# A change to a kernel

A Trainium2 kernel in Tile. Each change is traced through the code before it is run; then its result is given, and at the end why.

## The inputs

From the reference program:

~~~python
D_MODEL = 1024
BATCH = 1
SEQ = 256
DEPTH = 2
GRID_W = 64
CTX_LEN = 256
EPS = 1e-6
N_DIR = 2
D_CONV = D_MODEL // 4
D_MLSTM = D_MODEL // 2
D_LRU = D_MODEL // 4
D_MIX = D_CONV + D_MLSTM + D_LRU
CONV_WIDTH = 31
MLSTM_HEADS = 4
MLSTM_HD = D_MLSTM // MLSTM_HEADS
MLSTM_CHUNK = 128
LRU_HEADS = 4
LRU_BW = D_LRU // LRU_HEADS
LRU_CONV_WIDTH = 4
LRU_C = 8.0
SPLITS = (D_CONV, D_CONV, D_MLSTM, D_MLSTM, D_MLSTM, D_MLSTM,
          N_DIR * MLSTM_HEADS, N_DIR * MLSTM_HEADS, D_LRU, D_LRU)
IN_COLS = sum(SPLITS)
N_GROUPS = 4
EXPERTS_PER_GROUP = 4
N_EXPERTS = N_GROUPS * EXPERTS_PER_GROUP
TOP_K = 2
D_EXPERT = 512
kernel_name = 'hybrid_conv_mlstm_rglru_hmoe_dit'
~~~

The reference program's inputs, by name, type and shape:

~~~text
x: float32 [1, 256, 1024]
c: float32 [1, 1024]
ctx: float32 [1, 256, 1024]
c_ctx: float32 [1024]
w_mod: float32 [2, 1024, 6144]
b_mod: float32 [2, 6144]
norm1_g: float32 [2, 1024]
norm2_g: float32 [2, 1024]
w_in: float32 [2, 1024, 3088]
conv_w: float32 [2, 31, 256]
conv_b: float32 [2, 256]
conv_ln_g: float32 [2, 256]
conv_ln_b: float32 [2, 256]
mlstm_b_i: float32 [2, 2, 4]
mlstm_b_f: float32 [2, 2, 4]
mlstm_norm_g: float32 [2, 512]
lru_conv_w: float32 [2, 2, 4, 256]
lru_conv_b: float32 [2, 2, 256]
lru_w_a: float32 [2, 2, 4, 64, 64]
lru_b_a: float32 [2, 2, 256]
lru_w_x: float32 [2, 2, 4, 64, 64]
lru_b_x: float32 [2, 2, 256]
lru_lambda: float32 [2, 2, 256]
w_out: float32 [2, 1024, 1024]
w_rg: float32 [2, 1024, 4]
b_rg: float32 [2, 4]
w_re: float32 [2, 1024, 16]
b_re: float32 [2, 16]
w_gate: float32 [2, 16, 1024, 512]
w_up: float32 [2, 16, 1024, 512]
w_down: float32 [2, 16, 512, 1024]
final_g: float32 [1024]
~~~

## The kernel

This version passes the check below. Parts that the changes do not touch are left out, as marked.

~~~python
from contextlib import ExitStack
import concourse.bass as bass
import concourse.tile as tile
from concourse import mybir
from concourse._compat import with_exitstack
F32 = mybir.dt.float32
F32R = mybir.dt.float32r
I32 = mybir.dt.int32
AF = mybir.ActivationFunctionType
OP = mybir.AluOpType
AX = mybir.AxisListType
P = 128
D = 1024
KC = 8
NE = 16
EPS = 1e-6
BIG = 1e30
DH = 128
NTAP = 31
C_IDENT, C_MB0, C_MB1, C_TRI0, C_TRI1, C_STRICT, C_IOTA = [128 * i for i in range(7)]
C_MISC = 128 * 7
NCONST = C_MISC + 32
RING = 7
OVER = 6
RING2 = (1, 1)
ORDER = [4 * g + j for j in range(4) for g in (0, 2, 1, 3)]
@with_exitstack
def hybrid_kernel(ctx, tc, x, c, cx, c_ctx, w_mod, b_mod, norm1_g, norm2_g, w_in, conv_w, conv_b, conv_ln_g,
                  conv_ln_b, mlstm_b_i, mlstm_b_f, mlstm_norm_g, lru_conv_w, lru_conv_b, lru_w_a, lru_b_a,
                  lru_w_x, lru_b_x, lru_lambda, w_out, w_rg, b_rg, w_re, b_re, w_gate, w_up, w_down, final_g,
                  consts, out, dbg=None):
    nc = tc.nc
    V, S, G, T = nc.vector, nc.scalar, nc.gpsimd, nc.tensor
    keep = ctx.enter_context(tc.tile_pool(name="keep", bufs=1))
    ring = ctx.enter_context(tc.tile_pool(name="ring", bufs=RING))
    dram = ctx.enter_context(tc.tile_pool(name="dram", bufs=1, space=bass.MemoryType.DRAM))
    box = {}
    def show(name, ap):
        if dbg is not None and name in dbg:
            nc.sync.dma_start(dbg[name], ap)
    Yd = dram.tile([NE, P, D], F32, name="Yd", tag="Yd")
    cnt = [0]
    def bank(shape=(P, 512)):
        cnt[0] += 1
        return box["ps"].tile(list(shape), F32, tag="ps", name=f"ps{cnt[0]}", bufs=box["nps"])
    def kt(shape, dt=F32, name=None, tag=None, bufs=1):
        return keep.tile(list(shape), dt, name=name, tag=tag or name, bufs=bufs)
    blob = kt([P, NCONST], name="blob")
    nc.scalar.dma_start(blob[:, 0:P], consts[:, 0:P])
    ident = blob[:, C_IDENT:C_IDENT + P]
    maskb = [blob[:, C_MB0:C_MB0 + P], blob[:, C_MB1:C_MB1 + P]]
    tri = [blob[:, C_TRI0:C_TRI0 + P], blob[:, C_TRI1:C_TRI1 + P]]
# ... lines 53 to 58 left out
    def halves(a):
        return a[0].rearrange("(i p) d -> p i d", p=P)
    def hload(a, name, tag, pool=None):
        t = (pool or keep).tile([P, 2, D], F32, name=name, tag=tag, bufs=1)
        nc.sync.dma_start(t, halves(a))
        return t
    def pair(tag, name, dt=F32):
        return [kt([P, 4, 512], dt, name=f"{name}{h}", tag=f"{tag}{h}") for h in "ab"]
    ones = kt([P, P], name="ones")
    V.memset(ones, 1.0)
    def rows(a, s, **kw):
        return a.rearrange(s, **kw)
    r1 = "l (k p) -> (l k) p"
    r2 = "l d (k p) -> (l d k) p"
    groups = [
# ... lines 74 to 77 left out
        [("bm1", rows(b_mod[1], "(k p) -> k p", p=P)), ("ba", rows(lru_b_a, r2, p=P)),
         ("bx", rows(lru_b_x, r2, p=P)), ("lam", rows(lru_lambda, r2, p=P)),
         ("lcw", rows(lru_conv_w, "l d j (k p) -> (l d j k) p", p=P))],
        [("cw", rows(conv_w, "l j (k p) -> (l j k) p", p=P))],
    ]
    col = {}
    rtall = kt([P, 4, P], name="rtall", tag="uLa")
    rts = []
    for gi, grp in enumerate(groups):
        rt = rtall[:, gi]
        o = 0
        for name, ap in grp:
# ... lines 90 to 92 left out
            o += n
        rts.append((rt, o))
        if gi == 1:
            nc.scalar.dma_start(blob[:, P:], consts[:, P:])
    def columns(gi):
        rt, o = rts[gi]
        pc = kt([P, o], name=f"pc{gi}")
        ps = bank()
        T.transpose(ps[:, :o], rt[:o, :], ident[:o, :o])
        V.tensor_copy(pc, ps[:, :o])
        for name, _ in groups[gi]:
            _, o0, n = col[name]
            col[name] = pc[:, o0:o0 + n]
    cS = kt([P, KC, 32], name="cS")
    V.memset(cS, 0.0)
    cwh = kt([P, 2 * NTAP * 2], name="cwh")
# ... lines 109 to 111 left out
    def first_columns():
        columns(0)
        S.activation(cS[:, :, 0], col["c"], AF.Silu)
        S.activation(cS[:, :, 1], col["cc"], AF.Silu)
    def other_columns():
        for gi in (1, 2, 3):
            columns(gi)
        V.tensor_scalar(cwh, col["cw"], 0.5, None, op0=OP.mult)
        for name, t in halfs.items():
            V.tensor_scalar(t, col[name], 0.5, None, op0=OP.mult)
# ... lines 122 to 124 left out
        V.tensor_scalar(lt, lam, -1.0, 0.0, op0=OP.mult, op1=OP.max)
        V.scalar_tensor_tensor(lsp, lam, -1.0, lam, op0=OP.mult, op1=OP.min)
        S.activation(lsp, lsp, AF.Exp)
        S.activation(lsp, lsp, AF.Ln, bias=onec)
        V.tensor_tensor(lsp, lsp, lt, op=OP.add)
        V.tensor_scalar(scol, lsp, -4.0, None, op0=OP.mult)
        V.tensor_scalar(snh, lsp, 2.0, None, op0=OP.mult)
    bif, brt = [], []
    for l in range(2):
        t = kt([P, 16], name=f"bif{l}")
        nc.scalar.dma_start(t[:, 0:8], mlstm_b_i[l].rearrange("d h -> (d h)").partition_broadcast(P))
        nc.scalar.dma_start(t[:, 8:16], mlstm_b_f[l].rearrange("d h -> (d h)").partition_broadcast(P))
        bif.append(t)
        t = kt([P, 20], name=f"brt{l}")
        nc.scalar.dma_start(t[:, 0:4], b_rg[l].partition_broadcast(P))
        nc.scalar.dma_start(t[:, 4:20], b_re[l].partition_broadcast(P))
        brt.append(t)
    modc = [kt([P, 48, 2], name=f"modc{l}") for l in range(2)]
    s1 = [kt([P, KC, 2], name=f"s1_{l}") for l in range(2)]
    s2 = [kt([P, KC, 2], name=f"s2_{l}") for l in range(2)]
    wn = [0]
    def wtile(src, shape, pool=None):
        wn[0] += 1
        t = (pool or ring).tile(list(shape), F32, tag="w", name=f"w{wn[0]}")
        nc.sync.dma_start(t, src)
        return t
    def split(eng, hi, lo, raw):
        S.copy(hi, raw)
        eng.tensor_tensor(lo, raw, hi.bitcast(F32), op=OP.subtract)
    def wsplit(w, a):
        raw = wcols(w, a)
        wn[0] += 1
        hi, lo = [ring.tile([P, KC, 256], F32R, tag="w", name=f"w{wn[0]}{p}") for p in "hl"]
        for hf in range(2):
            sl = slice(4 * hf, 4 * hf + 4)
            split((V, G)[hf], hi[:, sl], lo[:, sl], raw[:, sl])
        return hi, lo
    def wcols(w, a, n=256):
        return wtile(w[:, a:a + n].rearrange("(k p) f -> p k f", p=P), [P, KC, n])
    def mod_mm(l, q, tmp):
        ps = bank()
        for hf in range(2):
            w = wcols(w_mod[l], q * 512 + hf * 256)
            for k in range(KC):
                j = k % 4
                T.matmul(ps[32 * j:32 * j + 32, hf * 256:hf * 256 + 256], cS[:, k, :], w[:, k, :],
                         start=(k < 4), stop=(k >= 4))
        mp = tmp.tile([P, 512], F32, tag="t2", name=f"mp{l}_{q}")
        S.copy(mp, ps)
        return mp
    def mod_fin(l, q, mp):
        ps2 = bank([P, 4, P])
        for f in range(4):
            T.transpose(ps2[:, f, :], mp[:, f * P:f * P + P], ident)
        mc = modc[l][:, 4 * q:4 * q + 4, :]
        V.tensor_reduce(mc, ps2.rearrange("p f (j m) -> p f m j", m=32)[:, :, 0:2, :], axis=AX.X, op=OP.add)
        b = col[f"bm{l}"][:, 4 * q:4 * q + 4]
        V.tensor_tensor(mc, mc, b.unsqueeze(2).to_broadcast([P, 4, 2]), op=OP.add)
    def mod_pair(l, q, tmp):
        mod_fin(l, q, mod_mm(l, q, tmp))
    def mod_scale(dst, l, ch, g):
        for m in range(2):
            V.scalar_tensor_tensor(dst[l][:, :, m], modc[l][:, 8 * ch:8 * ch + 8, m], 1.0,
                                   col[g][:, 8 * l:8 * l + 8], op0=OP.add, op1=OP.mult)
    def gate_rows(l, ch, pool, tag, ms, bufs=1):
        g = {}
        for m in ms:
            t = pool.tile([P, D], F32, tag=tag, name=f"gr{l}_{ch}_{m}", bufs=bufs)
            for hf in range(2):
                ps = bank()
                for f in range(4):
                    k = 8 * ch + 4 * hf + f
                    T.transpose(ps[:, f * P:f * P + P], modc[l][:, k, m:m + 1].to_broadcast([P, P]), ident)
                S.copy(t[:, hf * 512:hf * 512 + 512], ps)
            g[m] = t
        return g
    def rstd_of(src, tmp, tag="t4"):
        cnt[0] += 1
        ss = tmp.tile([P, 4], F32, tag="sm", name=f"ss{cnt[0]}")
        junk = tmp.tile([P, D], F32, tag=tag, name=f"jk{cnt[0]}")
        S.activation(junk, src, AF.Square, accum_out=ss[:, 0:1])
        V.tensor_scalar(ss[:, 1:2], ss[:, 0:1], 1.0 / D, EPS, op0=OP.mult, op1=OP.add)
        G.tensor_tensor(ss[:, 2:3], ss[:, 1:2], mhalf[:, 0:1], op=OP.pow)
        return ss[:, 2:3], junk
    def norm_nat(h, tmp, tag="t4"):
        xs = []
        for i in range(2):
            r, xn = rstd_of(h[:, i, :], tmp, tag)
            V.tensor_scalar(xn, h[:, i, :], r, None, op0=OP.mult)
            xs.append(xn)
        return xs
    def norm_T(xs, m, l, sc, ch, dst, lo, c0, perm, tmp):
        for kp in range(4):
            ps = bank([P, 2, 2, P])
            for kk in range(2):
                k = 2 * kp + kk
                for i in range(2):
                    T.transpose(ps[:, kk, i, :], xs[i][:, k * P:k * P + P], ident)
            k2 = slice(2 * (kp % 2), 2 * (kp % 2) + 2)
            d = dst[kp // 2][:, k2, c0:c0 + 256]
            if lo is None:
                raw = d
            else:
                cnt[0] += 1
                raw = tmp.tile([P, 2, 256], F32, "t2", f"un{cnt[0]}")
            for kk in range(2):
                k = 2 * kp + kk
                o = raw[:, kk]
                src = ps[:, kk].rearrange("p i t -> p (i t)")
                if perm:
                    o = o.rearrange("p (w r) -> p r w", r=4)
                    src = src.rearrange("p (r w) -> p r w", r=4)
                if kk == 0:
                    S.activation(o, src, AF.Identity, bias=modc[l][:, 8 * ch + k, m:m + 1],
                                 scale=sc[l][:, k, m:m + 1])
                else:
                    V.tensor_scalar(o, src, sc[l][:, k, m:m + 1], modc[l][:, 8 * ch + k, m:m + 1],
                                    op0=OP.mult, op1=OP.add)
            if lo is not None:
                split(V, d, lo[kp // 2][:, k2, c0:c0 + 256], raw)
    def thin1(w, srcs, nt, tmp, name):
        ps = bank()
        n = nt * P
        for si, src in enumerate(srcs):
            for k in range(KC):
                j = k % 4
                T.matmul(ps[32 * j:32 * j + 32, :n], w[:, k, :], src[k // 4][:, k % 4, :n],
                         start=(si == 0 and k < 4), stop=(si == len(srcs) - 1 and k >= 4))
        sb = tmp.tile([P, 512], F32, tag="t2", name=f"{name}s")
        S.copy(sb[:, :n], ps[:, :n])
        return sb
    def thin2(sb, nt):
        ps2 = bank([P, 4, P])
        for i in range(nt):
            T.transpose(ps2[:, i, :], sb[:, i * P:i * P + P], ident)
        return ps2.rearrange("p i (j m) -> p i m j", m=32)[:, 0:nt]
    def mixer(l, hs, fill):
        last = l == 1
        nseq = 1 if last else 2
        NO = 256 * nseq
        nto = 2 * nseq
        with tc.tile_pool(name=f"mx{l}", bufs=1, reuse_waits="tile") as mx, \
                tc.tile_pool(name=f"mp{l}", bufs=1, space=bass.MemoryType.PSUM, reuse_waits="tile") as mps:
            box["ps"], box["nps"] = mps, 8
            NB = {"t2": 4, "t4": 4, "q4": 6, "sm": 4}
            class tmp:
                @staticmethod
                def tile(shape, dt, tag, name, bufs=None):
                    return mx.tile(list(shape), dt, tag=tag, name=name, bufs=bufs or NB[tag])
            def t4(name, shape):
                return tmp.tile(shape, F32, "t4", f"{name}{l}")
            def q4(name, shape):
                return tmp.tile(shape, F32, "q4", f"{name}{l}")
            def t2(name, shape=(P, 512)):
                return tmp.tile(shape, F32, "t2", f"{name}{l}")
            def sm(name, shape, dt=F32, tag=None):
                return mx.tile(list(shape), dt, name=f"{name}{l}", tag=tag or name)
            def pump(n=1):
                for _ in range(n):
                    late = box.pop("late", None)
                    if fill:
                        box["late"] = fill.pop(0)(tmp)
                    if late:
                        late()
# ... lines 289 to 304 left out
            def U(u, k):
                return u[k // 4][:, k % 4, :]
            def zT(w, c0, n):
                ps = bank()
                hi, lo = w
                j = 0
                for a, b in ((hi, uh), (lo, uh), (hi, ul)):
                    for k in range(KC):
                        T.matmul(ps[:, :n], a[:, k, c0:c0 + P], U(b, k)[:, :n], start=(j == 0), stop=(j == 3 * KC - 1))
                        j += 1
                return ps
            def znat(ws, i):
                ps = bank()
                for hp, (hi, lo) in enumerate(ws):
                    j = 0
                    for a, b in ((hi, uh), (lo, uh), (hi, ul)):
                        for k in range(KC):
                            T.matmul(ps[:, 256 * hp:256 * hp + 256], U(b, k)[:, i * P:i * P + P], a[:, k, :],
                                     start=(j == 0), stop=(j == 3 * KC - 1))
                            j += 1
                return ps
# ... lines 326 to 338 left out
            AB = sm("AB", [P, 4, 64])
# ... lines 340 to 345 left out
            LT = sm("LT", [64, 4])
# ... lines 347 to 354 left out
            def gates1():
                gt["s"] = thin1(w16, [[t.bitcast(F32) for t in u] for u in (uh, ul)], 4, tmp, f"g{l}")
            def gates2():
                pg = thin2(gt["s"], 4)
                V.tensor_reduce(ig, pg[:, :, 0:16, :], axis=AX.X, op=OP.add)
                V.tensor_tensor(ig, ig, bif[l][:, None, :].to_broadcast([P, 4, 16]), op=OP.add)
                V.tensor_scalar(fm, ig[:, :, 8:16], 0.0, None, op0=OP.min)
                V.scalar_tensor_tensor(fe, ig[:, :, 8:16], -1.0, ig[:, :, 8:16], op0=OP.mult, op1=OP.min)
                S.activation(fe, fe, AF.Exp)
                S.activation(fe, fe, AF.Ln, bias=onec)
                for d in range(2):
                    V.tensor_tensor(Lf[:, :, 32 * d:32 * d + 4], fm[:, :, 4 * d:4 * d + 4],
                                    fe[:, :, 4 * d:4 * d + 4], op=OP.subtract)
# ... lines 368 to 381 left out
            def gates4():
                AT = t2("AT", (64, 4, P))
# ... lines 384 to 387 left out
                MT = t2("MT", (64, 4, P))
# ... lines 389 to 400 left out
            def gates5():
                pmn = bank([P, 4, 64])
                for i in range(4):
                    T.transpose(pmn[:, i, :], gt["MT"][:, i, :], ident[:64, :64])
                for d in range(2):
                    V.tensor_copy(Mn[:, :, 4 * d:4 * d + 4], pmn[:, :, 32 * d:32 * d + 4])
                V.tensor_tensor(emt, Mn, Bn, op=OP.add)
                S.activation(emt, emt, AF.Exp, scale=-1.0)
# ... lines 409 to 503 left out
            def st_tile(i):
                pS = bank([P, 4, P])
                for hd in range(4):
                    T.matmul(pS[:, hd, :], kT[:, hd, i * P:i * P + P], qT[:, hd, i * P:i * P + P],
                             start=True, stop=True)
                STs[i] = tmp.tile([P, 4, P], F32, "st", f"st{l}_{i}", 2)
                S.copy(STs[i], pS)
# ... lines 511 to 517 left out
            def chunk_a(n):
# ... lines 519 to 521 left out
                for d in range(2):
# ... lines 523 to 525 left out
                    for hd in range(4):
                        T.transpose(pM[:, hd, :], Mn[:, i, 4 * d + hd:4 * d + hd + 1].to_broadcast([P, P]), ident)
                    e = P - 1 if d == 0 else 0
                    nx = tmp.tile([P, 16], F32, "nx", f"nx{l}_{n}_{d}", 6)
# ... lines 530 to 533 left out
                    if n < 3:
# ... lines 535 to 542 left out
                        for hd in range(4):
                            T.transpose(pk[:, hd, :], kT[:, hd, i * P:i * P + P], ident)
                        for hd in range(4):
                            S.activation(kw[:, hd, :], pk[:, hd, :], AF.Copy, scale=nx[:, 8 + hd:9 + hd])
                    if outp:
                        X = X2_[:, d]
# ... lines 549 to 560 left out
            def chunk_b(n):
                for d in range(2):
                    i, outp, nx, kw, X, qs = ch_[n, d]
                    Cd = Cs[d]
                    if outp:
                        dn = tmp.tile([P, 8], F32, "dn", f"dn{l}_{n}_{d}", 4)
                        nums = []
                        for hp in range(2):
# ... lines 569 to 574 left out
                            V.tensor_copy(dn[:, 2 * hp:2 * hp + 2], pN[:, :, 128])
                            nums.append(pN)
                    if n < 3:
                        for hp in range(2):
# ... lines 579 to 601 left out
            if l == 0:
                z = q4("zero", [P, D])
                G.memset(z, 0.0)
                for e in range(0, NE, 2):
                    for ee in range(2):
                        nc.sync.dma_start(Yd[e + ee, 64:P, :], z[64 * ee:64 * ee + 64, :])
            wvs = [wsplit(w_in[l], 1536 + 256 * hp) for hp in range(2)]
            def v_tile(i):
                ps = znat(wvs, i)
                S.copy(va[:, i, :, 0:P], ps.rearrange("p (h e) -> p h e", h=4))
# ... lines 612 to 618 left out
            v_tile(3)
            pump()
            chunk_b(0)
            v_tile(0)
# ... lines 623 to 626 left out
            v_tile(1)
            pump()
            xnat = t4("xnat", [P, nto, 256])
            bst = sm("bst", [P, 4, 6])
            bag = sm("bag", [P, 4, 4])
            def ln_in():
                for i in range(nto):
                    ps = bank([P, 2, P])
                    for ch in range(2):
                        T.transpose(ps[:, ch, :], acc[:, ch].rearrange("p s t -> p (s t)")[:, i * P:i * P + P], ident)
                    flat = ps.rearrange("p c e -> p (c e)")
                    V.bn_stats(bst[:, i, :], flat)
                    V.bn_aggr(bag[:, i, 0:2], bst[:, i, :])
                    V.tensor_scalar(bag[:, i, 2:3], bag[:, i, 1:2], EPS, None, op0=OP.add)
                    G.tensor_tensor(bag[:, i, 3:4], bag[:, i, 2:3], mhalf[:, 0:1], op=OP.pow)
                    V.tensor_scalar(xnat[:, i, :], flat, bag[:, i, 0:1], bag[:, i, 3:4], op0=OP.subtract, op1=OP.mult)
            def unperm(t, *src):
                if last:
                    return (t.rearrange("p (r w) -> p w r", r=4),
                            *(a.rearrange("p (w r) -> p w r", r=4) for a in src))
                return (t, *src)
            def ln_out():
                for ch in range(2):
                    ps = bank()
                    for i in range(nto):
                        T.transpose(ps[:, i * P:i * P + P], xnat[:, i, ch * P:ch * P + P], ident)
                    ci = slice(2 * l + ch, 2 * l + ch + 1)
                    y, th = t2(f"y{ch}"), t2(f"th{ch}")
                    S.activation(th[:, :NO], ps[:, :NO], AF.Tanh, scale=halfs["lg"][:, ci], bias=halfs["lb"][:, ci])
                    S.activation(y[:, :NO], ps[:, :NO], AF.Identity, scale=halfs["lg"][:, ci], bias=halfs["lb"][:, ci])
                    m = t2(f"mc{ch}")
                    o, a, b = unperm(m[:, :NO], th[:, :NO], y[:, :NO])
                    V.scalar_tensor_tensor(o, a, 1.0, b, op0=OP.add, op1=OP.mult)
# ... lines 660 to 663 left out
            def lru_gate(ch):
                ps = zT(wgl, ch * P, NO)
                g1, g2 = t2(f"g1{ch}"), t2(f"g2{ch}")
                S.copy(g1[:, :NO], ps[:, :NO])
                G.tensor_tensor(g2[:, :NO], g1[:, :NO], g1[:, :NO], op=OP.mult)
                G.tensor_tensor(g2[:, :NO], g2[:, :NO], g1[:, :NO], op=OP.mult)
                V.scalar_tensor_tensor(g2[:, :NO], g2[:, :NO], 0.044715, g1[:, :NO], op0=OP.mult, op1=OP.add)
                S.activation(g2[:, :NO], g2[:, :NO], AF.Tanh, scale=0.7978845608028654)
                V.scalar_tensor_tensor(g1[:, :NO], g2[:, :NO], 1.0, g1[:, :NO], op0=OP.add, op1=OP.mult)
                m = t2(f"ml{ch}")
                o, a, b = unperm(m[:, :NO], rh[:, ch, :], g1[:, :NO])
                V.scalar_tensor_tensor(o, a, 0.5, b, op0=OP.mult, op1=OP.mult)
                split(V, mixOh[:, 2 + ch, :], mixOl[:, 2 + ch, :], m[:, :NO])
# ... lines 677 to 683 left out
            def o_tile(i):
                ps = znat(wos, i)
                ogs[i] = og = t2(f"og{i}")
                S.activation(og, ps, AF.Tanh, scale=0.5)
                V.scalar_tensor_tensor(og, og, 1.0, ngh, op0=OP.add, op1=OP.mult)
            def fin_a(i):
                mst = tmp.tile([P, 4, 6], F32, "mst", f"mst{l}_{i}", 2)
                mag = tmp.tile([P, 4, 4], F32, "mag", f"mag{l}_{i}", 2)
# ... lines 692 to 701 left out
            def fin_b(i):
                ps = bank([P, 4, P])
                for hd in range(4):
                    T.transpose(ps[:, hd, :], hacc[:, i, hd * P:hd * P + P], ident)
                if last:
                    hi, lo = (m.rearrange("p h (r w) -> p h w r", r=4)[:, :, 32 * i:32 * i + 32, :]
                              for m in (mixM[0], mixM[1]))
                    src = ps.rearrange("p h (w r) -> p h w r", r=4)
                    for hd in range(4):
                        split(V, hi[:, hd], lo[:, hd], src[:, hd])
                else:
                    split(V, mixM[0][:, i], mixM[1][:, i], ps)
# ... lines 714 to 718 left out
            else:
                mixM[0] = sm("mixMh", [P, nto, 4, P], F32R, tag="C")
                mixM[1] = kt([P, nto, 4, P], F32R, name=f"mixMl{l}", tag="hl")
            ot = (0, 1) if last else (2, 3, 0, 1)
            for n, i in enumerate(ot):
                o_tile(i)
                fin_a(i)
                if n == 0:
                    ln_out()
                if n > 0:
                    fin_b(ot[n - 1])
            pump(100)
            mod_scale(s2, l, 4, "n2")
            fin_b(ot[-1])
# ... lines 733 to 735 left out
            def MX(p, k, i):
                if 2 <= k < 6:
                    return mixM[p][:, k - 2, i * P:i * P + P] if last else mixM[p][:, i, k - 2, :]
                return (mixOh, mixOl)[p][:, k % 4, i * P:i * P + P]
            def w_o(qd, ip):
# ... lines 741 to 744 left out
                for i in range(2):
                    j = 0
                    for a, p in ((hi, 0), (lo, 0), (hi, 1)):
                        for k in kord:
                            T.matmul(ps[:, i, :], MX(p, k, 2 * ip + i), a[:, k, :], start=(j == 0),
                                     stop=(j == 3 * KC - 1))
                            j += 1
                yt = t2(f"yt{qd}{ip}", (P, 2, 256))
                V.tensor_tensor(yt, ps, gr[ip][:, None, 256 * qd:256 * qd + 256].to_broadcast([P, 2, 256]),
                                op=OP.mult)
# ... lines 755 to 760 left out
            else:
                hs = [hload(x, "hl", "uLa"), hload(cx, "hc", "uLb")]
                for qd, ip in ((0, 1), (1, 1), (0, 0), (1, 0), (2, 1), (2, 0), (3, 1), (3, 0)):
                    w_o(qd, ip)
            for m, h in enumerate(hs):
                show(f"h{m}_a{l}", h)
        return hs
    def moe(l, hs, fill):
        last = l == 1
        NT = 2 if last else 4
        NTOK = NT * P
        with tc.tile_pool(name=f"mo{l}", bufs=1, reuse_waits="tile") as mo, \
                tc.tile_pool(name=f"op{l}", bufs=1, space=bass.MemoryType.PSUM, reuse_waits="tile") as ops:
            box["ps"], box["nps"] = ops, 6
            NB = {"t2": 3, "t4": 2, "gr": NT // 2, "sm": 4, "t8": 2}
            def mt(name, shape, dt=F32, tag=None, bufs=1):
                return mo.tile(list(shape), dt, name=f"{name}{l}", tag=tag or name, bufs=bufs)
            class tmp:
                @staticmethod
                def tile(shape, dt, tag, name, bufs=None):
                    return mo.tile(list(shape), dt, tag=tag, name=name, bufs=bufs or NB[tag])
            ne = [-1]
            slots = ["r"] * RING + ["m"] * RING2[l] + (["hl", "uTa", "uTb"], ["uLa", "uLb", "uTa", "uTb"])[l]
            def ewt(src, shape):
                wn[0] += 1
                ne[0] += 1
                kind = slots[ne[0] % len(slots)]
                if kind == "r":
                    t = ring.tile(list(shape), F32, tag="w", name=f"w{wn[0]}")
                elif kind == "m":
                    t = mo.tile(list(shape), F32, tag="w2", name=f"w{wn[0]}", bufs=RING2[l])
                else:
                    t = kt(shape, name=f"w{wn[0]}", tag=kind)
                nc.sync.dma_start(t, src)
                return t
            vT = pair("uT", f"vT{l}")
            for mm in range(NT // 2 - 1, -1, -1):
                norm_T(norm_nat(hs[mm], tmp, ("t4", "gr")[mm]), mm, l, s2, 3, vT, None, 256 * mm, False, tmp)
            pl = thin2(thin1(box["wr"], [vT], NT, tmp, f"r{l}"), NT)
            lg = mt("lg", [P, NT, 20])
            V.tensor_reduce(lg, pl[:, :, 0:20, :], axis=AX.X, op=OP.add)
            V.tensor_tensor(lg, lg, brt[l][:, None, :].to_broadcast([P, NT, 20]), op=OP.add)
            d4 = desc4[:, None, :].to_broadcast([P, NT, 4])
            def bc(t, n=4):
                return t.unsqueeze(2).to_broadcast([P, NT, n])
            m4 = [mt(f"m4_{j}", [P, NT, 4]) for j in range(6)]
            m1 = [mt(f"m1_{j}", [P, NT]) for j in range(8)]
            def first_max(src, oh, mx_):
                V.tensor_reduce(mx_, src, axis=AX.X, op=OP.max)
                V.tensor_tensor(oh, src, bc(mx_), op=OP.is_ge)
                V.tensor_tensor(oh, oh, d4, op=OP.mult)
                V.tensor_reduce(m1[7], oh, axis=AX.X, op=OP.max)
                V.tensor_tensor(oh, oh, bc(m1[7]), op=OP.is_equal)
# ... lines 814 to 817 left out
            V.tensor_reduce(m1[1], eg, axis=AX.X, op=OP.add)
            e16 = mt("e16", [P, NT, 4, 4])
            for i in range(NT):
                V.tensor_tensor(e16[:, i], lg[:, i, 4:20].rearrange("p (g j) -> p g j", g=4),
# ... lines 822 to 833 left out
            V.tensor_tensor(w2, w1, m1[4], op=OP.mult)
            A1 = mt("A1", [P, NT, 4, 4])
            A2 = mt("A2", [P, NT, 4, 4])
            for i in range(NT):
                for A, oh in ((A1, oh1), (A2, oh2)):
# ... lines 839 to 841 left out
            AA = mt("AA", [P, NT, NE])
            V.tensor_tensor(AA, A1, A2, op=OP.add)
            vh = mt("vh", [P, NT, D], F32R)
            vl = mt("vl", [P, NT, D], F32R)
            for i in range(NT):
                for hf in range(2):
                    ps = bank()
                    for f in range(4):
                        T.transpose(ps[:, f * P:f * P + P], vT[hf][:, f, i * P:i * P + P], ident)
                    sl = slice(512 * hf, 512 * hf + 512)
                    S.copy(vh[:, i, sl], ps)
                    V.tensor_tensor(vl[:, i, sl], ps, vh[:, i, sl].bitcast(F32), op=OP.subtract)
            AAf = AA.rearrange("p i e -> p (i e)")
            pp = bank([P, 2, NT, NE])
            T.matmul(pp[:, 0].rearrange("p i e -> p (i e)"), strict, AAf, start=True, stop=True)
            T.matmul(pp[:, 1].rearrange("p i e -> p (i e)"), ones, AAf, start=True, stop=True)
            run = mt("run", [P, NT, NE])
            pos = mt("pos", [P, NT, NE])
            V.tensor_copy(run[:, 0, :], pp[:, 1, 0, :])
            for i in range(1, NT):
                V.tensor_tensor(run[:, i, :], run[:, i - 1, :], pp[:, 1, i, :], op=OP.add)
            V.tensor_copy(pos[:, 0, :], pp[:, 0, 0, :])
            V.tensor_tensor(pos[:, 1:, :], run[:, 0:NT - 1, :], pp[:, 0, 1:, :], op=OP.add)
            pm1 = mt("pm1", [P, NT, NE])
            V.scalar_tensor_tensor(pm1, pos, 1.0, AA, op0=OP.add, op1=OP.mult)
            cnti = mt("cnti", [P, NE + 1], I32)
            cntf = mt("cntf", [P, NE + 1])
            V.tensor_copy(cntf[:, 0:NE], run[:, NT - 1, :])
            V.tensor_reduce(cntf[:, NE:NE + 1], cntf[:, 0:NE], axis=AX.X, op=OP.max)
            V.tensor_copy(cnti, cntf)
            fits = mt("fits", [P, NT, NE])
            V.tensor_scalar(fits, pos, float(P) - 0.5, None, op0=OP.is_lt)
            row = mt("row", [P, NT, NE])
            V.tensor_tensor(row, pos, fits, op=OP.mult)
            V.tensor_tensor(row, row, ebase[:, None, :].to_broadcast([P, NT, NE]), op=OP.add)
            rowf = mt("rowf", [P, 2, NT])
            rowi = mt("rowi", [P, 2, NT], I32)
            wsel = mt("wsel", [P, 2, NT])
            Wt = mt("Wt", [P, NT, NE])
            wtmp = mt("wtmp", [P, NT, NE])
            for cc, (A, w) in enumerate(((A1, w1), (A2, w2))):
                V.tensor_tensor(wtmp, A, row, op=OP.mult)
                V.tensor_reduce(rowf[:, cc, :], wtmp, axis=AX.X, op=OP.add)
                V.tensor_tensor(wtmp, A, bc(w, NE), op=OP.mult)
                if cc == 0:
                    V.tensor_copy(Wt, wtmp)
# ... lines 888 to 894 left out
            X2 = ops.tile([P, 512], F32, name=f"X2_{l}", tag="X2")
            Y2 = ops.tile([P, 512], F32, name=f"Y2_{l}", tag="Y2")
# ... lines 897 to 899 left out
            def onehot(pr):
                P2 = tmp.tile([P, NT, 256], F32R, "t4", f"P2_{l}_{pr}")
                for j in range(2):
                    e = ORDER[2 * pr + j]
                    for i in range(NT):
                        V.tensor_scalar(P2[:, i, j * P:j * P + P], iota1, pm1[:, i, e:e + 1], None, op0=OP.is_equal)
                XT = tmp.tile([P, KC, 256], F32, "t8", f"XT{l}_{pr}")
                st[pr] = XT, P2
            def gather(pr, cp):
                XT, P2 = st[pr]
                ps = bank([P, 2, 256])
                for cc in range(2):
                    k = 2 * cp + cc
                    n = 0
                    for i in range(NT):
                        for v in (vh, vl):
                            T.matmul(ps[:, cc, :], v[:, i, k * P:k * P + P], P2[:, i, :], start=(n == 0),
                                     stop=(n == 2 * NT - 1))
                            n += 1
                if cp % 2 == 0:
                    S.copy(XT[:, 2 * cp:2 * cp + 2, :], ps)
                else:
                    V.tensor_copy(XT[:, 2 * cp:2 * cp + 2, :], ps)
            def load_w(e):
                ws = [None] * 4
                for hf in range(2):
                    for g, w in enumerate((w_gate, w_up)):
                        ws[2 * g + hf] = ewt(w[l, e, 512 * hf:512 * hf + 512, :].rearrange("(k p) f -> p k f", p=P),
                                             [P, 4, 512])
                for hf in range(2):
                    ws.append(ewt(w_down[l, e, 256 * hf:256 * hf + 256, :].rearrange("(k p) f -> p k f", p=P),
                                  [P, 2, D]))
                return ws
            def gu(x, b, ps, ws):
                XT = st[x // 2][0]
                c0 = (x % 2) * P + (0, 64, 96)[b]
                w, q = (64, 512) if b == 0 else (32, 256)
                o0 = 256 if b == 2 else 0
                for k in range(KC):
                    for t in range(P // w):
                        g, f0 = (t, 0) if b == 0 else (t // 2, 256 * (t % 2))
                        T.matmul(ps[w * t:w * t + w, o0:o0 + q], XT[:, k, c0:c0 + w],
                                 ws[2 * g + k // 4][:, k % 4, f0:f0 + q], start=(k == 0), stop=(k == KC - 1))
            def evac(x, b, ps):
                gs = tmp.tile([P, 512], F32, "t2", f"gs{l}_{x}_{b}")
                S.copy(gs, ps)
                return gs
            def act(x, b, gs):
                pt = bank([P, 4, P])
                for f in range(4):
                    T.transpose(pt[:, f, :], gs[:, f * P:f * P + P], ident)
                sg = tmp.tile([P, 4, 64], F32, "sg", f"sg{l}_{x}_{b}", 2)
                hT = tmp.tile([P, 4, 64], F32, "hT", f"hT{l}_{x}_{b}", 3)
                S.activation(sg, pt[:, :, 0:64], AF.Silu)
                V.tensor_tensor(hT, sg, pt[:, :, 64:128], op=OP.mult)
                return hT
            def down(b, hT, ps, ws):
                w, q = (64, 512) if b == 0 else (32, 256)
                o0 = 256 if b == 2 else 0
                for k in range(4):
                    if b == 0:
                        hk = hT[:, k, :]
                    else:
                        hk = hT[:, 2 * (b - 1) + k % 2, 32 * (k // 2):32 * (k // 2) + 32]
                    for t in range(P // w):
                        T.matmul(ps[w * t:w * t + w, o0:o0 + q], hk, ws[4 + k // 2][:, k % 2, q * t:q * t + q],
                                 start=(k == 0), stop=(k == 3))
            def store(x, b, ps, n_s):
                e = ORDER[x]
                Y = tmp.tile([P, 512], F32, "Y", f"Y{l}_{x}_{b}", 3)
                if b == 0:
                    S.copy(Y, ps)
                    nc.scalar.dma_start(Yd[e, 0:64, :].rearrange("s (h f) -> h s f", f=512), Y)
                else:
                    V.tensor_copy(Y, ps)
                    for c in range(2):
                        s0 = 64 + 32 * c
                        nc.scalar.dma_start(Yd[e, s0:s0 + 32, :].rearrange("s (h f) -> h s f", f=256),
                                            Y[:, 256 * c:256 * c + 256], cond=(n_s > s0))
            def overflow():
                n_any = nc.values_load(cnti[0:1, NE:NE + 1], min_val=0, max_val=NTOK)
                with tc.If(n_any > P):
                    cw = mt("cw", [P, NT, NE + 1])
                    cw2 = mt("cw2", [P, NT, NE])
                    V.memset(cw, 0.0)
                    vT = pair("uT", f"vTo{l}")
                    for i in range(NT):
                        for hf in range(2):
                            vn = tmp.tile([P, 512], F32, "t2", f"vn{i}{hf}")
                            sl = slice(512 * hf, 512 * hf + 512)
                            V.tensor_tensor(vn, vh[:, i, sl].bitcast(F32), vl[:, i, sl].bitcast(F32), op=OP.add)
                            ps = bank([P, 4, P])
                            for f in range(4):
                                T.transpose(ps[:, f, :], vn[:, f * P:f * P + P], ident)
                            V.tensor_copy(vT[hf][:, :, i * P:i * P + P], ps)
                    V.scalar_tensor_tensor(cw[:, :, 0:NE], pm1, float(P) + 0.5, Wt, op0=OP.is_gt, op1=OP.mult)
                    with tc.For_i(0, NE, 1) as ei:
                        def lw(w, a, b, shape):
                            src = w[l][bass.ds(ei, 1), a:b, :].rearrange("o (k p) f -> p (o k) f", p=P)
                            wn[0] += 1
                            t = ring.tile(shape, F32, tag="w", name=f"w{wn[0]}")
                            nc.sync.dma_start(t, src)
                            return t
                        g = [lw(w_gate, 512 * q, 512 * q + 512, [P, 4, 512]) for q in range(2)]
                        u = [lw(w_up, 512 * q, 512 * q + 512, [P, 4, 512]) for q in range(2)]
                        dn = [lw(w_down, 256 * q, 256 * q + 256, [P, 2, D]) for q in range(2)]
                        for i in range(NT):
                            pgu = [bank(), bank()]
                            for w, ps in zip((g, u), pgu):
                                for k in range(KC):
                                    T.matmul(ps, vT[k // 4][:, k % 4, i * P:i * P + P], w[k // 4][:, k % 4, :], start=(k == 0),
                                             stop=(k == KC - 1))
                            fh = mo.tile([P, 512], F32, tag="t2", name=f"fh{i}", bufs=3)
                            S.activation(fh, pgu[0], AF.Silu)
                            V.tensor_tensor(fh, fh, pgu[1], op=OP.mult)
                            V.tensor_scalar(fh, fh, cw[:, i, 0:1], None, op0=OP.mult)
                            pt = bank()
                            for f in range(4):
                                T.transpose(pt[:, f * P:f * P + P], fh[:, f * P:f * P + P], ident)
                            ht = mo.tile([P, 512], F32, tag="t2", name=f"ft{i}", bufs=3)
                            V.tensor_copy(ht, pt)
                            hh = hs[i // 2][:, i % 2, :]
                            for hf in range(2):
                                py = bank()
                                for k in range(4):
                                    T.matmul(py, ht[:, k * P:k * P + P], dn[k // 2][:, k % 2, 512 * hf:512 * hf + 512],
                                             start=(k == 0), stop=(k == 3))
                                yt = mo.tile([P, 512], F32, tag="t2", name=f"fy{i}{hf}", bufs=3)
                                sl = slice(512 * hf, 512 * hf + 512)
                                V.tensor_tensor(yt, py, gr[i // 2][:, sl], op=OP.mult)
                                V.tensor_tensor(hh[:, sl], hh[:, sl], yt, op=OP.add)
                        V.tensor_copy(cw2, cw[:, :, 1:NE + 1])
                        V.tensor_copy(cw[:, :, 0:NE], cw2)
            onehot(0)
            for cp in range(4):
                gather(0, cp)
            for x in range(NE):
                e = ORDER[x]
                ws = load_w(e)
                pr = x // 2 + 1
                more = pr < NE // 2
                if more and x % 2 == 0:
                    onehot(pr)
                n_e = T.value_load(cnti[0:1, e:e + 1], min_val=0, max_val=NTOK)
                n_s = nc.values_load(cnti[0:1, e:e + 1], engines=(mybir.EngineType.Activation,), min_val=0,
                                     max_val=NTOK)
                pa = bank()
                gu(x, 0, pa, ws)
                ga = evac(x, 0, pa)
                with tc.If(n_e > 64):
                    gu(x, 1, X2, ws)
                    with tc.If(n_e > 96):
                        gu(x, 2, X2, ws)
                gb = evac(x, 1, X2)
                if more:
                    gather(pr, 2 * (x % 2))
                hA = act(x, 0, ga)
                hB = act(x, 1, gb)
                if more:
                    gather(pr, 2 * (x % 2) + 1)
                py = bank()
                down(0, hA, py, ws)
                store(x, 0, py, n_s)
                with tc.If(n_e > 64):
                    down(1, hB, Y2, ws)
                    with tc.If(n_e > 96):
                        down(2, hB, Y2, ws)
                store(x, 1, Y2, n_s)
                if x == OVER:
                    gr = gate_rows(l, 5, mo, "gr", (0,) if last else (0, 1), NT // 2)
                    overflow()
            Yf = Yd.rearrange("e s d -> (e s) d")
            while fill:
                pend = fill.pop(0)(tmp)
                pend()
            ys = []
            for i in range(NT):
                y = tmp.tile([P, 2, D], F32, "t8", f"yl{l}_{i}") if i < 2 else \
                    kt([P, 2, D], name=f"yl{l}_{i}", tag=f"uT{'ab'[i - 2]}")
                ys.append(y)
                for cc in range(2):
                    G.indirect_dma_start(out=y[:, cc, :], out_offset=None, in_=Yf,
                                         in_offset=bass.IndirectOffsetOnAxis(ap=rowi[:, cc, i:i + 1], axis=0),
                                         bounds_check=NE * P - 1, oob_is_err=False)
            hn = [hs[0]] if last else [kt([P, 2, D], name="hn", tag="hl"), hs[1]]
            for i in range(NT):
                h, y = hs[i // 2][:, i % 2, :], ys[i]
                S.activation(y[:, 0, :], y[:, 0, :], AF.Copy, scale=wsel[:, 0, i:i + 1])
                for hf in range(2):
                    sl = slice(512 * hf, 512 * hf + 512)
                    V.scalar_tensor_tensor(y[:, 0, sl], y[:, 1, sl], wsel[:, 1, i:i + 1], y[:, 0, sl],
                                           op0=OP.mult, op1=OP.add)
                    V.tensor_tensor(y[:, 0, sl], y[:, 0, sl], gr[i // 2][:, sl], op=OP.mult)
                    G.tensor_tensor(hn[i // 2][:, i % 2, sl], h[:, sl], y[:, 0, sl], op=OP.add)
            hs = hn
            for mm, h in enumerate(hs):
                show(f"h{mm}_b{l}", h)
            if last:
                fg = tmp.tile([P, D], F32, "t4", "fg")
# ... lines 1099 to 1104 left out
    def mod_late(l, q, tmp):
        mp = mod_mm(l, q, tmp)
        def fin():
            mod_fin(l, q, mp)
            if (l, q) == (1, 3):
                mod_scale(s1, 1, 1, "n1")
        return fin
# ... lines 1112 to 1117 left out
_INS = ['x', 'c', 'ctx', 'c_ctx', 'w_mod', 'b_mod', 'norm1_g', 'norm2_g', 'w_in', 'conv_w', 'conv_b', 'conv_ln_g',
        'conv_ln_b', 'mlstm_b_i', 'mlstm_b_f', 'mlstm_norm_g', 'lru_conv_w', 'lru_conv_b', 'lru_w_a', 'lru_b_a',
        'lru_w_x', 'lru_b_x', 'lru_lambda', 'w_out', 'w_rg', 'b_rg', 'w_re', 'b_re', 'w_gate', 'w_up', 'w_down',
        'final_g']
_OUTS = [((1, 256, 1024), 'float32')]
# ... lines 1123 to 1139 left out
def kernel(**inputs):
# ... lines 1141 to 1147 left out
    for name in _INS + ['consts']:
        a = _constants() if name == 'consts' else _np.ascontiguousarray(inputs[name])
        arrays[f"in_{name}_dram"] = a
        args.append(nc.dram_tensor(f"in_{name}_dram", a.shape, _mybir.dt.from_np(a.dtype), kind="ExternalInput").ap())
    for i, (shape, dtype) in enumerate(_OUTS):
        dt = _mybir.dt.from_np(_np.dtype(dtype))
        args.append(nc.dram_tensor(f"out_{i}_dram", shape, dt, kind="ExternalOutput").ap())
    with _tile.TileContext(nc) as tc:
        hybrid_kernel(tc, *args)
    r = _run(nc, [arrays], core_ids=[0])
    got = tuple(r.results[0][f"out_{i}_dram"] for i in range(len(_OUTS)))
    return got[0]
~~~

## The check

Each version is built for the chip and then run in the instruction-level simulator with its race detector on. The run must end, and the outputs must be finite and agree with the reference within bounds. A version can fail by a data race, a semaphore race, a deadlock, NaN or inf, wrong values, a read of memory that it has not written, or a refusal by the build. The simulator fills memory that was never written with NaN and refuses most reads of bytes that still belong to an earlier tile. Tile gives a tile its slot at its first write; tiles of one tag take their slots in the order in which the code first writes them, while other ready work may be reordered; a deadlock over slots is found when the kernel is built.

## Change 1, to the kernel above

~~~diff
--- before.py
+++ after.py
@@ -21,7 +21,7 @@
 C_MISC = 128 * 7
 NCONST = C_MISC + 32
 RING = 7
-OVER = 6
+OVER = 2
 RING2 = (1, 1)
 ORDER = [4 * g + j for j in range(4) for g in (0, 2, 1, 3)]
 @with_exitstack
@@ -780,7 +780,10 @@
                 def tile(shape, dt, tag, name, bufs=None):
                     return mo.tile(list(shape), dt, tag=tag, name=name, bufs=bufs or NB[tag])
             ne = [-1]
-            slots = ["r"] * RING + ["m"] * RING2[l] + (["hl", "uTa", "uTb"], ["uLa", "uLb", "uTa", "uTb"])[l]
+            slots = ["m"] * RING2[l] + (["hl", "uTa", "uTb"], ["uLa", "uLb", "uTa", "uTb"])[l]
+            n_r = 6 * (OVER + 1) % (len(slots) + RING)
+            assert n_r <= RING
+            slots = ["r"] * n_r + slots + ["r"] * (RING - n_r)
             def ewt(src, shape):
                 wn[0] += 1
                 ne[0] += 1
@@ -793,10 +796,20 @@
                     t = kt(shape, name=f"w{wn[0]}", tag=kind)
                 nc.sync.dma_start(t, src)
                 return t
+            def pump(n=1):
+                for _ in range(n):
+                    late = box.pop("late", None)
+                    if fill:
+                        box["late"] = fill.pop(0)(tmp)
+                    if late:
+                        late()
+            pump(2)
             vT = pair("uT", f"vT{l}")
             for mm in range(NT // 2 - 1, -1, -1):
                 norm_T(norm_nat(hs[mm], tmp, ("t4", "gr")[mm]), mm, l, s2, 3, vT, None, 256 * mm, False, tmp)
-            pl = thin2(thin1(box["wr"], [vT], NT, tmp, f"r{l}"), NT)
+            rs = thin1(box["wr"], [vT], NT, tmp, f"r{l}")
+            pump()
+            pl = thin2(rs, NT)
             lg = mt("lg", [P, NT, 20])
             V.tensor_reduce(lg, pl[:, :, 0:20, :], axis=AX.X, op=OP.add)
             V.tensor_tensor(lg, lg, brt[l][:, None, :].to_broadcast([P, NT, 20]), op=OP.add)
@@ -851,6 +864,7 @@
                     sl = slice(512 * hf, 512 * hf + 512)
                     S.copy(vh[:, i, sl], ps)
                     V.tensor_tensor(vl[:, i, sl], ps, vh[:, i, sl].bitcast(F32), op=OP.subtract)
+            pump(2)
             AAf = AA.rearrange("p i e -> p (i e)")
             pp = bank([P, 2, NT, NE])
             T.matmul(pp[:, 0].rearrange("p i e -> p (i e)"), strict, AAf, start=True, stop=True)
@@ -920,16 +934,22 @@
                     S.copy(XT[:, 2 * cp:2 * cp + 2, :], ps)
                 else:
                     V.tensor_copy(XT[:, 2 * cp:2 * cp + 2, :], ps)
-            def load_w(e):
-                ws = [None] * 4
-                for hf in range(2):
-                    for g, w in enumerate((w_gate, w_up)):
-                        ws[2 * g + hf] = ewt(w[l, e, 512 * hf:512 * hf + 512, :].rearrange("(k p) f -> p k f", p=P),
-                                             [P, 4, 512])
-                for hf in range(2):
-                    ws.append(ewt(w_down[l, e, 256 * hf:256 * hf + 256, :].rearrange("(k p) f -> p k f", p=P),
-                                  [P, 2, D]))
-                return ws
+            wt = []
+            def ahead(done, less=0):
+                while len(wt) < min(6 * NE, 6 * done + len(slots) - less):
+                    x, j = divmod(len(wt), 6)
+                    e = ORDER[x]
+                    if j < 4:
+                        w, hf = (w_gate, w_up)[j % 2], j // 2
+                        src = w[l, e, 512 * hf:512 * hf + 512, :].rearrange("(k p) f -> p k f", p=P)
+                        wt.append(ewt(src, [P, 4, 512]))
+                    else:
+                        hf = j - 4
+                        src = w_down[l, e, 256 * hf:256 * hf + 256, :].rearrange("(k p) f -> p k f", p=P)
+                        wt.append(ewt(src, [P, 2, D]))
+            def load_w(x):
+                g0, u0, g1, u1, d0, d1 = wt[6 * x:6 * x + 6]
+                return [g0, g1, u0, u1, d0, d1]
             def gu(x, b, ps, ws):
                 XT = st[x // 2][0]
                 c0 = (x % 2) * P + (0, 64, 96)[b]
@@ -982,16 +1002,7 @@
                     cw = mt("cw", [P, NT, NE + 1])
                     cw2 = mt("cw2", [P, NT, NE])
                     V.memset(cw, 0.0)
-                    vT = pair("uT", f"vTo{l}")
-                    for i in range(NT):
-                        for hf in range(2):
-                            vn = tmp.tile([P, 512], F32, "t2", f"vn{i}{hf}")
-                            sl = slice(512 * hf, 512 * hf + 512)
-                            V.tensor_tensor(vn, vh[:, i, sl].bitcast(F32), vl[:, i, sl].bitcast(F32), op=OP.add)
-                            ps = bank([P, 4, P])
-                            for f in range(4):
-                                T.transpose(ps[:, f, :], vn[:, f * P:f * P + P], ident)
-                            V.tensor_copy(vT[hf][:, :, i * P:i * P + P], ps)
+                    vT = tmp.tile([P, KC, P], F32, "t4", f"vTo{l}")
                     V.scalar_tensor_tensor(cw[:, :, 0:NE], pm1, float(P) + 0.5, Wt, op0=OP.is_gt, op1=OP.mult)
                     with tc.For_i(0, NE, 1) as ei:
                         def lw(w, a, b, shape):
@@ -1004,10 +1015,18 @@
                         u = [lw(w_up, 512 * q, 512 * q + 512, [P, 4, 512]) for q in range(2)]
                         dn = [lw(w_down, 256 * q, 256 * q + 256, [P, 2, D]) for q in range(2)]
                         for i in range(NT):
+                            for hf in range(2):
+                                vn = tmp.tile([P, 512], F32, "t2", f"vn{i}{hf}")
+                                sl = slice(512 * hf, 512 * hf + 512)
+                                V.tensor_tensor(vn, vh[:, i, sl].bitcast(F32), vl[:, i, sl].bitcast(F32), op=OP.add)
+                                ps = bank([P, 4, P])
+                                for f in range(4):
+                                    T.transpose(ps[:, f, :], vn[:, f * P:f * P + P], ident)
+                                V.tensor_copy(vT[:, 4 * hf:4 * hf + 4, :], ps)
                             pgu = [bank(), bank()]
                             for w, ps in zip((g, u), pgu):
                                 for k in range(KC):
-                                    T.matmul(ps, vT[k // 4][:, k % 4, i * P:i * P + P], w[k // 4][:, k % 4, :], start=(k == 0),
+                                    T.matmul(ps, vT[:, k, :], w[k // 4][:, k % 4, :], start=(k == 0),
                                              stop=(k == KC - 1))
                             fh = mo.tile([P, 512], F32, tag="t2", name=f"fh{i}", bufs=3)
                             S.activation(fh, pgu[0], AF.Silu)
@@ -1030,12 +1049,13 @@
                                 V.tensor_tensor(hh[:, sl], hh[:, sl], yt, op=OP.add)
                         V.tensor_copy(cw2, cw[:, :, 1:NE + 1])
                         V.tensor_copy(cw[:, :, 0:NE], cw2)
+            ahead(0)
             onehot(0)
             for cp in range(4):
                 gather(0, cp)
             for x in range(NE):
                 e = ORDER[x]
-                ws = load_w(e)
+                ws = load_w(x)
                 pr = x // 2 + 1
                 more = pr < NE // 2
                 if more and x % 2 == 0:
@@ -1065,13 +1085,12 @@
                     with tc.If(n_e > 96):
                         down(2, hB, Y2, ws)
                 store(x, 1, Y2, n_s)
+                ahead(x + 1, RING if x == OVER else 0)
                 if x == OVER:
                     gr = gate_rows(l, 5, mo, "gr", (0,) if last else (0, 1), NT // 2)
                     overflow()
+                    ahead(x + 1)
             Yf = Yd.rearrange("e s d -> (e s) d")
-            while fill:
-                pend = fill.pop(0)(tmp)
-                pend()
             ys = []
             for i in range(NT):
                 y = tmp.tile([P, 2, D], F32, "t8", f"yl{l}_{i}") if i < 2 else \
~~~

### Trace

1. Hunks in order.
 - `OVER` goes from 6 to 2, which moves `gate_rows` and `overflow()` to x = 2.
 - `slots` is reordered around `n_r`; it touches tags w, w2, hl, uTa, uTb, uLa, uLb.
 - `pump` is defined in `moe` and called 2 + 1 + 2 times; it touches ring, t2, ps banks and `modc[1]`.
 - `thin1` and `thin2` are split by a pump.
 - `load_w` becomes the list `wt` plus `ahead`.
 - The overflow `vT` becomes one [P, 8, P] tile of tag t4, filled per `i` inside the `For_i`.
 - Calls `ahead(0)`, `ahead(x + 1, ...)` and `ahead(x + 1)` are added.
 - The `while fill` drain is removed.

2. `slots` by hand. For l = 0 the base list is m, hl, uTa, uTb (4), so n_r = 18 % 11 = 7 and the assert holds. The list is r×7, m, hl, uTa, uTb, length 11. For l = 1 the base is m, uLa, uLb, uTa, uTb (5), so n_r = 18 % 12 = 6. The list is r×6, m, uLa, uLb, uTa, uTb, r, length 12. Both lists still name seven r.

3. Is every weight in `wt` before `load_w(x)` slices it? `ahead(0)` loads 11 (l = 0), and x = 0 needs 6. `ahead(x)` leaves 6x + 11 entries, and 6x + 6 are needed. The last trip is capped by `6 * NE` = 96, and x = 15 slices 90 to 95. At x = 3 for l = 0, 24 are needed: 23 exist before the overflow and the second `ahead(3)` raises the count to 29.

4. Does a prefetch wait on a tile whose reader comes later in the code? With l = 0, `ahead(x + 1)` reaches index 6(x + 1) + 10. Its slot predecessor is 11 lower, 6x + 5, the last weight of expert x, whose matmuls are already written. With l = 1 it is 6(x + 1) + 11 - 12, the same index. The first trip needs hl, uTa and uTb (uLa and uLb too for l = 1). uTa and uTb held `vT`, last read by the transposes feeding `vh`, which stand before `ahead(0)`. The overflow no longer reads that pair. Those slots were already weight slots in the passing order.

5. Order of the six weights. j = 0..3 gives gate half 0, up half 0, gate half 1, up half 1. `g0, u0, g1, u1, d0, d1` is returned as `[g0, g1, u0, u1, d0, d1]`, matching `ws[2 * g + k // 4]` and `ws[4 + k // 2]`. Both source slices are the old ones with `e = ORDER[x]`.

6. The ring at the overflow. `ahead(2)` at the end of x = 1 has already loaded 23 (l = 0), so `ahead(3, 7)`, limit 22, adds nothing. Indices 18 to 22 sit in m, hl, uTa, uTb and one r. That r tile took the slot of index 11, expert 1's last weight. Live across the overflow: one ring tile. The loop body makes 2 + 2 + 2 = 6 tiles of tag w. The other six slots held indices 12 to 17, all expert 2, finished in code before `overflow()`. 1 + 6 = 7 fits exactly. For l = 1, 24 are loaded, and index 23 is r in the slot of index 11. Again six remain, held by 12 to 17. The limit `18 + 12 - 7` = 23 adds nothing. After the loop, `ahead(3)` takes 23 to 28 (l = 0), six ring tiles, into the slots the loop gave back.

7. The new overflow `vT` in t4, bufs 2. Its size is 8 × 128 × 4 = 4096 bytes, equal to the [P, D] tiles t4 already holds. At x = 2, P2_1 was last read by `gather(1, 3)` at x = 1. P2_2 is live through x = 3. So one slot is live and one is free for vTo. P2_3 comes at x = 4, after the If. No cycle.

8. `vT` is created outside `For_i` but first written inside it. Could an iteration read stale data? Each `i` writes `vT[:, 4 * hf:4 * hf + 4, :]` for both halves, all eight k, before `T.matmul(ps, vT[:, k, :], ...)`. `cw2` is likewise created outside the loop and first written by `V.tensor_copy(cw2, ...)` inside it, so that form has a match in the base. The rewrite for the next `i` is a WAR against the matmuls, which Tile tracks. Features k = 4·hf + f pair with `w[k // 4][:, k % 4, :]`, the same product as before.

9. t2 and banks in the loop. `vn`, `fh`, `ht` and `yt` rotate over 3 slots, and each is consumed before the third successor needs its slot. The transpose bank is evacuated before `pgu` is read. At most three or four of the six ps banks are live, and X2 and Y2 make eight in all. The vector add has both inputs in SBUF from partition 0, and the copy reads one PSUM input, so both are legal.

10. Moving the overflow earlier: its operands are `pm1`, `Wt`, `cnti`, `vh` and `vl`, all built before the expert loop. `gr` is made just before it from `modc[l]` chunk 5, which the mixer's `pump(100)` must have finished in either version. The additions to `hh` are read only by the final add. The gr tag held the norm tiles of mm = 1, released by then.

11. The pumps. Trips with items 0 to 3: p1 does mm0; p2 does mm1, fin0; p3 does mm2, fin1; p4 does mm3, fin2; p5 does fin3. Five calls drain exactly four items. `(l, q) == (1, 3)` in `mod_late` triggers `s1`, which fits a list of q = 0..3, the shift and scale chunks the next norm needs. The list itself is in lines 1112 to 1117, left out; a fifth item would leave a pending `late`, but nothing printed shows one. For l = 1 an empty list makes pump a no-op, and `box.pop("late", None)` tolerates that.

12. Slots during the pumps. t2, bufs 3: after pump(2) mp1 is live, then `rs`, then mp2, three in all. fin1 frees mp1 and `thin2(rs, NT)` frees `rs`. The final pump(2) needs mp3 beside mp2. Ring: two w tiles per item, each released by its matmuls. Where `box["wr"]` lies is left out, but even one ring slot leaves six. Banks: one or two at a time. `box["ps"]` is already `ops`.

13. PSUM bits in `mod_mm`: the second half's start clears bits of the quadrant after the first half's group has ended, and the Trainium skill's page on PSUM says data stays. No group is open elsewhere in that quadrant of the bank.

14. Weighing. The riskiest new access is the ring during the overflow, with one prefetched weight live beside six loop tiles. The count 1 + 6 = `RING`, forced by `n_r`, closes it. The next risk is the unseen length of `fill`, which five pumps match if it is four. The forecast is that the version will pass.

Verdict before the run: it passes the check (chance of passing: 84 in 100).

### Result

The version passed the check.

## Why change 1 passed

A near version deadlocked:

~~~text
DeadlockException: Deadlock detected!
Tile w100_4646 (needed by I-4647, InstDMACopy from kernel.py::797) is waiting for a slot of tag 'w2' of pool 'mo0' (bufs=1); all of that tag's slots are held by w83_3878.
Tile w101_4648 (needed by I-4649, InstDMACopy from kernel.py::797) is waiting for a slot of tag 'hl' of pool 'keep' (bufs=1); all of that tag's slots are held by w84_3880.
Tile w102_4650 (needed by I-4651, InstDMACopy from kernel.py::797) is waiting for a slot of tag 'uTa' of pool 'keep' (bufs=1); all of that tag's slots are held by w85_3882.
[cut]
~~~

From that version to this one:

~~~diff
--- before.py
+++ after.py
@@ -1000,5 +1000,5 @@
                 n_any = nc.values_load(cnti[0:1, NE:NE + 1], min_val=0, max_val=NTOK)
                 with tc.If(n_any > P):
-                    cw = ring.tile([P, NT, NE + 1], F32, tag="w", name=f"cw{l}")
+                    cw = mt("cw", [P, NT, NE + 1])
                     cw2 = mt("cw2", [P, NT, NE])
                     V.memset(cw, 0.0)
@@ -1086,5 +1086,5 @@
                         down(2, hB, Y2, ws)
                 store(x, 1, Y2, n_s)
-                ahead(x + 1, RING+4 if x == OVER else 0)
+                ahead(x + 1, RING if x == OVER else 0)
                 if x == OVER:
                     gr = gate_rows(l, 5, mo, "gr", (0,) if last else (0, 1), NT // 2)
~~~

The tightest place is tag `w` during `overflow()` at x = 2. The code decides it: `ring` has `bufs=RING`, 7 slots.

The earlier `ahead(2)` has already loaded 23 weights for l = 0, indices 0 to 22. `n_r` = 18 % 11 = 7 puts indices 18 to 21 in w2, hl, uTa and uTb, so only index 22 is a live ring tile. Each loop trip needs six more, `g`, `u` and `dn`, which makes 7. `cw = mt("cw", [P, NT, NE + 1])` keeps `cw` out of that sum.

The near version takes `cw` from `ring.tile(..., tag="w")` and holds it through the loop: 1 + 1 + 6 = 8 tiles for 7 slots. Its `RING+4` frees no slot beyond what `RING` does, since 18 + 11 - 11 = 18 is below the 23 already loaded. This version's limit, 22, is below 23 too.

The message fits. `w83` in w2 is index 18, and `w100` is index 29 (eleven more weights plus six loop tiles). `w100` waits for `w83`, whose readers in expert 3 come after the overflow. The printed lines are thus followers, and the tag `w` wait is likely in the cut part.

On a chip. No chip run of this version is shown, and a pass in the simulator leaves that open.

The trace in hindsight. One detail is false: step 4 counts hl among the slots that the first trip needs for l = 1 too, but the list for l = 1, as step 2 gives it, has no hl. Nothing rested on it. Step 6 decided it: one prefetched weight beside six loop tiles equals `RING`, and it also saw that the reduced limit adds nothing. Recounted, both layers hold: index 22 for l = 0 and index 23 for l = 1 each follow index 11 in the ring, leaving 12 to 17. The trace did not name `cw`, the tile whose tag decides whether that sum, which has no slack, still fits. Steps 10, 11 and 12 rested partly on left-out lines: what `pump(100)` drains, the length of `fill`, and where `box["wr"]` lies. The pass settles that these give no checked failure in this version; it does not show the list's length.

To carry over. When weights are prefetched across a block that draws from the same tag, add the prefetched tiles still live, every tile that one loop trip needs and any tile held through the loop, then compare with `bufs`. Compare a reduced prefetch limit with what is already loaded as well: it can hold back new loads, but once it is at or below that count, lowering it further frees no slot.
